# A change to a kernel

A Trainium2 kernel in raw Bass. Each change is traced through the code before it is run; then its result is given, and at the end why.

## The inputs

From the reference program:

~~~python
D_MODEL = 1024
BATCH = 1
SEQ = 256
DEPTH = 2
N_META = 16
RWKV_HEAD_DIM = 64
RWKV_WIDTH = D_MODEL // 4
RWKV_HEADS = RWKV_WIDTH // RWKV_HEAD_DIM
DECAY_LORA = 32
AAA_LORA = 32
GATE_LORA = 64
DIFF_QK_DIM = 64
DIFF_V_DIM = 2 * DIFF_QK_DIM
DIFF_WIDTH = D_MODEL // 2
DIFF_HEADS = DIFF_WIDTH // DIFF_V_DIM
CONV_WIDTH = D_MODEL - RWKV_WIDTH - DIFF_WIDTH
CONV_K = 3
ROPE_THETA = 500000.0
ROPE_DIM = DIFF_QK_DIM // 4
Q_BLOCK = 128
D_FF = 2816
N_EXPERTS = 8
TOP_K = 2
MOE_BLOCK = 256
N_DENSE = (DEPTH + 1) // 2
N_MOE = DEPTH // 2
NORM_EPS = 1e-6
RWKV_GN_EPS = 64e-5
SUBLN_EPS = 1e-5
NEG_INF = -1e30
RWKV_COLS = 3 * RWKV_WIDTH + DECAY_LORA + AAA_LORA + GATE_LORA
DIFF_COLS = 2 * DIFF_HEADS * 2 * DIFF_QK_DIM + DIFF_HEADS * DIFF_V_DIM
CONV_COLS = 3 * CONV_WIDTH
IN_COLS = RWKV_COLS + DIFF_COLS + CONV_COLS
kernel_name = "hymba_rwkv7_diffattn_shortconv_moe"
~~~

The reference program's inputs, by name, type and shape:

~~~text
x: float32 [1, 256, 1024]
meta_tokens: float32 [16, 1024]
mix_norm_g: float32 [2, 1024]
w_in: float32 [2, 1024, 3200]
tm_mu: float32 [2, 896]
tm_w0: float32 [2, 256]
tm_w_decay_up: float32 [2, 32, 256]
tm_a0: float32 [2, 256]
tm_w_a_up: float32 [2, 32, 256]
tm_w_g_up: float32 [2, 64, 256]
tm_k_k: float32 [2, 256]
tm_k_a: float32 [2, 256]
tm_r_k: float32 [2, 4, 64]
tm_gn_g: float32 [2, 256]
tm_gn_b: float32 [2, 256]
da_q_norm_g: float32 [2, 64]
da_k_norm_g: float32 [2, 64]
da_lambda_q1: float32 [2, 64]
da_lambda_k1: float32 [2, 64]
da_lambda_q2: float32 [2, 64]
da_lambda_k2: float32 [2, 64]
da_subln_g: float32 [2, 128]
sc_conv_w: float32 [2, 3, 256]
w_out: float32 [2, 1024, 1024]
ffn_norm_g: float32 [2, 1024]
ffn_w_gate: float32 [1, 1024, 2816]
ffn_w_up: float32 [1, 1024, 2816]
ffn_w_down: float32 [1, 2816, 1024]
router_w: float32 [1, 1024, 8]
moe_w_gate: float32 [1, 8, 1024, 2816]
moe_w_up: float32 [1, 8, 1024, 2816]
moe_w_down: float32 [1, 8, 2816, 1024]
~~~

## The kernel

This version passes the check below. Parts that the changes do not touch are left out, as marked.

~~~python
import math
from collections import namedtuple
from contextlib import ExitStack
import numpy as np
import concourse.bass as bass
from concourse import mybir
F32 = mybir.dt.float32
F32R = mybir.dt.float32r
I32 = mybir.dt.int32
U32 = mybir.dt.uint32
ALU = mybir.AluOpType
ACT = mybir.ActivationFunctionType
AXX = mybir.AxisListType.X
P = 128
D = 1024
DC = D // P
SEQ = 256
META = 16
T = SEQ + META
TILES = [(0, 128), (128, 128), (256, 16)]
DEPTH = 2
HR, NR = 4, 64
RW = HR * NR
HD, DK = 4, 64
# ... lines 25 to 29 left out
NCH = IN_COLS // P
RWKV_CH, Q_CH, K_CH, V_CH, BG_CH, CG_CH, U_CH = 0, 7, 11, 15, 19, 21, 23
LAM_INIT = [0.8 - 0.6 * math.exp(-0.3 * i) for i in range(DEPTH)]
NORM_EPS, GN_EPS, SUB_EPS = 1e-6, 64e-5, 1e-5
CH = 32
NCHUNK = -(-T // CH)
E_HALF = math.exp(-0.5)
CAP = 96
# ... lines 38 to 41 left out
BIG_RING = 6
# ... lines 43 to 46 left out
(MIXG, FFNG, MU, W0, A0, KK, KA, RK, GNG, GNB, QG, KG, SUBG, CONV, LAMQ, LAMK) = (
    0, 8, 16, 23, 25, 27, 29, 31, 33, 35, 37, 38, 39, 40, 46, 47)
CONSTS = ["ident", "ones", "blk", "rope", "m16t", "m16", "moff", "m32s", "m32i", "causal", "tri"]
# ... lines 50 to 65 left out
    rope = np.zeros((P, P))
# ... lines 67 to 81 left out
def build(nc, A, out):
    ctx = ExitStack()
    with ctx:
# ... lines 85 to 88 left out
        ps = ctx.enter_context(nc.psum_tensor("ps", [P, 8, 512], F32))
        hT = sb("hT", [P, DC, T])
        hnT = sb("hnT", [P, DC, T])
# ... lines 92 to 97 left out
        C = namedtuple("Tables", CONSTS)(*(cst[:, P * k:P * k + P] for k in range(len(CONSTS))))
        o = P * len(CONSTS)
        cosT, sinT, resetT = (cst[:, o + k * T:o + (k + 1) * T] for k in range(3))
        iotaT = cst[:, o + 3 * T:o + 3 * T + wide]
        epsT = sb("epsT", [P, 3])
        msT = sb("msT", [P, 4 * T])
        rsT = sb("rsT", [P, 4 * T])
        small = sb("small", [P, 64])
        router = sb("router", [P, DC, NE])
        ARENA = 33216
        arena_at = nc.sbuf_base
        arena = sb("arena", [P, ARENA])
        used = [0]
        def carve(*shape):
            n = int(np.prod(shape))
            v = arena[:, used[0]:used[0] + n]
            used[0] += n
            assert used[0] <= ARENA, used[0]
            if len(shape) == 1:
                return v
            names = "abcd"[:len(shape)]
            return v.rearrange(f"p ({' '.join(names)}) -> p {' '.join(names)}",
                               **{n: s for n, s in zip(names, shape)})
        projT = carve(NCH, T + 2)
        sqT = carve(DC, T)
# ... lines 123 to 126 left out
        eT, cumT, PtT, AtT, KtT, KhT, aT, gT, kkT, bT, BtT, RtT, bonusT, kks = (carve(2, T) for _ in range(14))
        cvT = kks
        tokAV = carve(3, 2, 256)
        tokBK = carve(2, 2, 256)
        mark = used[0]
        m16, mt16, moff, m2, mt2, ntm, qm = (carve(4, P) for _ in range(7))
        rbm, rkm = ([carve(4, P), carve(4, P), carve(4, TILES[2][1])] for _ in range(2))
        wT = carve(2, T)
        nv = carve(256)
        zTok = carve(3, 256)
# ... lines 137 to 149 stand in the diff
            o = used[0]
            carve(int(np.prod(shape)))
            return nc.alloc_sbuf_tensor_at(name, [P, *shape], F32R, offset=arena_at + 4 * o)
        used[0] = 0
        big = carve(BIG_RING - SMALL_RING, SLOT)
        w_hi, w_lo = carve_parts("w_hi", PARTS, SLOT), carve_parts("w_lo", PARTS, SLOT)
        mark = used[0]
# ... lines 157 to 160 left out
        used[0] = mark
# ... lines 162 to 167 left out
        hnTok = carve(3, D)
# ... lines 169 to 178 left out
        stat = sb("stat", [P, 2, 6])
# ... lines 180 to 220 left out
        S = sems(
# ... lines 222 to 227 left out
            "tok_mm", "tok_ready", "mat_mm", "mat_ev", "lvl_mm", "lvl_act", "lvl_dve", "q1_ready",
# ... lines 229 to 235 stand in the diff
            "hi_ready", "lo_ready", "parts_used", "xd_hi_ready", "xd_lo_ready",
# ... lines 237 to 252 left out
        def vc(l, k, n=1):
            return vcol[:, l * ROWS + k:l * ROWS + k + n]
        def bc(ap, n):
            return ap.unsqueeze(1).broadcast_to([ap.shape[0], n, ap.shape[1]])
        def tail(ap, n):
            return ap.unsqueeze(len(ap.shape)).broadcast_to(list(ap.shape) + [n])
        def cur(c0, n=1):
            return projT[:, c0:c0 + n, 2:T + 2]
        def prev(c0, k, n=1):
# ... lines 262 to 268 stand in the diff
            sp.dma_start(cst[:], A["consts"]).then_inc(S.consts_in, 16)
            sp.dma_start(xTok[0:META, 0, :], A["meta_tokens"]).then_inc(S.x_in, 16)
            sp.dma_start(xTok[META:P, 0, :], A["x"][0, 0:P - META, :]).then_inc(S.x_in, 16)
            sp.dma_start(xTok[:, 1, :], A["x"][0, P - META:2 * P - META, :]).then_inc(S.x_in, 16)
            sp.dma_start(xTok[0:META, 2, :], A["x"][0, 2 * P - META:SEQ, :]).then_inc(S.x_in, 16)
            k = 0
            for stage in (mixer_loads(0),
                          ffn_loads(A["ffn_w_gate"][0], A["ffn_w_up"][0], A["ffn_w_down"][0]),
                          mixer_loads(1)):
                for src, width in stage:
# ... lines 279 to 283 left out
                    dst = slot(s)[:, 0:width].rearrange("p (c n) -> p c n", c=src.shape[1])
                    sp.dma_start(dst, src).then_inc(loaded[s], 16)
                    k += 1
            def item_loads(i, expert, first, end):
                pieces = list(ffn_loads(*(A[n][0, expert] for n in ("moe_w_gate", "moe_w_up", "moe_w_down"))))
                for j in range(first, end):
# ... lines 290 to 293 left out
                    dst = slot(j % BIG_RING).rearrange("p (c n) -> p c n", c=src.shape[1])
# ... lines 295 to 309 left out
            for i, (dst, rows) in enumerate(((out[0, 0:P - META, :], (META, P)),
                                             (out[0, P - META:2 * P - META, :], (0, P)),
# ... lines 312 to 318 stand in the diff
            done = [0]
            def step(ins):
# ... lines 321 to 326 stand in the diff
                pool.wait_ge(S.h_ready, DC * (2 * l + 1))
                pool.memset(projT[:, :, 0:2], 0.0).then_inc(S.pads_zero, 1)
                pool.wait_ge(S.pads_zero, l + 1)
                pool.wait_ge(S.proj_act, 13 * l + 4)
# ... lines 331 to 336 stand in the diff
                for j in range(3):
                    for c in range(2):
                        ins = pool.tensor_scalar((cvT if j else oT[:, 6:8, :])[:, c, :], prev(CG_CH + c, 2 - j)[:, 0, :],
                                                 vc(l, CONV + 2 * j + c), None, ALU.mult)
                        if c == 1:
                            step(ins)
# ... lines 343 to 352 stand in the diff
                b = l * ROWS
# ... lines 354 to 383 left out
            def root(banks, n, scale, eps):
                act.activation(msT[:, 0:n * T].rearrange("p (c t) -> p c t", c=n), ps[:, banks:banks + n, 0:T],
                               ACT.Sqrt, scale=scale, bias=epsT[:, eps:eps + 1]).then_inc(S.root_ready, 1)
# ... lines 387 to 394 left out
            def rwkv_lora_out(l):
                act.wait_ge(S.vhalf_ready, DEPTH)
                for k, dst in ((0, eT), (1, aT)):
                    act.wait_ge(S.lora_mm, 3 * l + k + 1)
                    for p in range(2):
                        act.activation(dst[:, p, :], ps[:, 2 + 2 * k + p, 0:T], ACT.Tanh, scale=0.5,
                                       bias=vhalf[:, l, 2 * k + p:2 * k + p + 1]).then_inc(S.lora_out, 1)
                act.wait_ge(S.lora_mm, 3 * l + 3)
                act.activation(gT, ps[:, 6:8, 0:T], ACT.Copy).then_inc(S.lora_out, 1)
            def rwkv_exp(l):
                act.wait_ge(S.decay_ready, l + 1)
                act.activation(PtT, cumT, ACT.Exp, scale=-1.0).then_inc(S.exp_ready, 1)
                act.activation(AtT, AtT, ACT.Exp, scale=-1.0).then_inc(S.exp_ready, 1)
                act.activation(KtT, cumT, ACT.Exp).then_inc(S.exp_ready, 1)
                act.activation(KhT[:, :, 0:256], KhT[:, :, 0:256], ACT.Exp).then_inc(S.exp_ready, 1)
# ... lines 410 to 416 stand in the diff
                                       ACT.Copy).then_inc(S.tok_ready, 1)
            def rwkv_levels(l, i):
                t0, n = TILES[i]
                g = 3 * l + i
                at = lvl(LVM, l, i)
                def copy(dst, bank, need):
# ... lines 423 to 480 stand in the diff
                act.wait_ge(loaded[slot_no], value)
                if parts is not None:
                    act.wait_ge(S.parts_used, parts)
                act.activation(w_hi[:, g % PARTS, :], slot(slot_no), ACT.Copy).then_inc(S.hi_ready, 1)
# ... lines 485 to 487 left out
            for l in range(DEPTH):
# ... lines 489 to 496 left out
                for n in range(0, NCH, 2):
                    act.wait_ge(S.proj_mm, NCH * l + n + 1)
                    act.activation(projT[:, n, 2:T + 2], ps[:, 0, 0:T], ACT.Copy).then_inc(S.proj_act, 1)
# ... lines 500 to 503 left out
                    if n == 16:
# ... lines 505 to 515 stand in the diff
                    norm_root(1)
                    dense_high(1)
                    dense_high(2)
                    for c in range(DC):
                        act.wait_ge(S.hn_ready, DC + c + 1)
                        act.activation(xd_hi[:, c, :], hnT[:, c, :], ACT.Copy).then_inc(S.xd_hi_ready, 1)
# ... lines 522 to 565 left out
            with act.Fori(0, n_items) as i:
                for j in range(FFNN):
# ... lines 568 to 578 left out
                    if j % 2 and 1 <= s <= FC // 2:
                        act.wait_ge(S.ht_mm, i * (FC // 2) + s)
                        act.activation(hm_hi[:, 2 * s - 2:2 * s, :],
                                       ps[:, 4 + (s - 1) % 2, 0:2 * CAP].rearrange("p (c t) -> p c t", c=2),
                                       ACT.Copy).then_inc(S.hm_hi_ready, 1)
                act.wait_ge(S.parts_used, i * FFNN + 2 * FFNN)
                for z in range(2):
                    act.activation(y_hi[0:CAP, 512 * z:512 * z + 512], ps[0:CAP, 6 + z, :], ACT.Copy,
                                   scale=gslot[0:CAP, :]).then_inc(S.y_hi_ready, 1)
                item_high(i + 1, PARTS - 1)
                gathered_high(i + 1)
# ... lines 590 to 596 stand in the diff
            def step(ins):
                done[0] += 1
                ins.then_inc(S.dve_chain, 1)
                dve.wait_ge(S.dve_chain, done[0])
            def inverse(k, n):
                dve.wait_ge(S.root_ready, k)
                dve.reciprocal(rsT[:, 0:n * T], msT[:, 0:n * T]).then_inc(S.rs_ready, 1)
                dve.wait_ge(S.rs_ready, k)
            def rs(n):
                return rsT[:, 0:n * T].rearrange("p (c t) -> p c t", c=n)
# ... lines 607 to 615 left out
            R, K, V = hxT[:, 0:2, :], hxT[:, 2:4, :], hxT[:, 4:6, :]
# ... lines 617 to 679 left out
            def masked(dst, bank, mask, n):
                for q in range(2):
                    ins = dve.tensor_tensor(dst[0:n, q::2, 0:n],
                                            ps[0:n, bank + q, 0:256].rearrange("p (a t) -> p a t", a=2)[:, :, 0:n],
                                            bc(mask[0:n, 0:n], 2), ALU.mult)
                ins.then_inc(S.mat_ev, 1)
# ... lines 686 to 706 stand in the diff
                    if have:
# ... lines 708 to 721 stand in the diff
                    i, r, n = c // 4, CH * (c % 4), min(CH, T - CH * c)
                    if c == 0:
                        dve.tensor_copy(uTok[0:n, 0, :], zTok[0:n, 0, :]).then_inc(S.u_ready, 1)
                    else:
                        dve.wait_ge(S.u_mm, 8 * l + c)
# ... lines 727 to 738 stand in the diff
                    else:
                        step(dve.tensor_tensor(pst, stT[:, c], tail(PtT[:, :, CH * c + CH - 1], NR), ALU.mult))
# ... lines 741 to 773 stand in the diff
# ... lines 774 to 776 left out
                    dve.wait_ge(S.p_ready, 24 * l + 2 * u + 2)
# ... lines 778 to 782 left out
                    dve.scalar_tensor_tensor(out=pd[0:n, b, 0:m], in0=prob[0:n, b, 0, 0:m], scalar=stat[0:n, b, 2:3],
                                             in1=scaled[0:n, 0:m], op0=ALU.mult,
                                             op1=ALU.subtract).then_inc(S.pd_ready, 1)
                def turned(u):
# ... lines 787 to 807 stand in the diff
# ... lines 808 to 830 left out
            for l in range(DEPTH):
                norm(2 * l, MIXG)
                for n in range(1, NCH, 2):
# ... lines 834 to 845 stand in the diff
# ... lines 846 to 939 left out
            with dve.Fori(0, n_items) as i:
# ... lines 941 to 963 left out
                for c in range(DC):
                    dve.wait_ge(S.scat_mm, DC * i + (c + 1))
                    dve.tensor_tensor(hT[:, c, :], ps[:, c % 4, 0:T], hT[:, c, :], ALU.add).then_inc(S.h_item, 1)
# ... lines 967 to 973 stand in the diff
# ... lines 974 to 1011 left out
            def head_sums(bank, x, signal):
                for p in range(x.shape[1]):
                    ins = mm(ps[:, bank + p, 0:T], C.blk, x[:, p, :], start=True, stop=True)
                ins.then_inc(signal, 1)
            def token_rows(l):
# ... lines 1017 to 1023 stand in the diff
                            pe.wait_ge(S.tok_ready, 5 * l + k - 1)
                        for j, z in enumerate((x, y)):
                            for p in range(2):
                                ins = pe.transpose(ps[0:n, bank, 256 * j + P * p:256 * j + P * p + P],
                                                   z[:, p, t0:t0 + n], C.ident)
                        ins.then_inc(S.tok_mm, 1)
                        k += 1
            def matrices(l, i):
                t0, n = TILES[i]
                g = 3 * l + i
                lm, la, ld = lvl(LVM, l, i), lvl(LVA, l, i), lvl(LVD, l, i)
                def products(bank, x, y):
                    for p in range(2):
                        for q in range(2):
                            ins = mm(ps[0:n, bank + q, P * p:P * p + n], x[64 * q:64 * q + 64, p, t0:t0 + n],
                                     y[64 * q:64 * q + 64, p, t0:t0 + n], start=True, stop=True)
                    ins.then_inc(S.mat_mm, 1)
                def quad(bank, x, y):
# ... lines 1042 to 1086 stand in the diff
                             start=True, stop=True)
                ins.then_inc(S.wt_mm, 1)
                for h in range(4):
# ... lines 1090 to 1122 stand in the diff
                    p, q = h // 2, 64 * (h % 2)
                    for i, (t0, n) in enumerate(TILES):
                        mm(ps[q:q + 64, 4 + h, t0:t0 + n], tokAV[0:n, i, 1, 64 * h:64 * h + 64], rkm[i][0:n, h, 0:n],
                           start=i == 0, stop=False, skip_group_check=True)
                        mm(ps[q:q + 64, 4 + h, t0:t0 + n], uTok[0:n, i, 64 * h:64 * h + 64], rbm[i][0:n, h, 0:n],
                           start=False, stop=False, skip_group_check=True)
                    for c in range(1, NCHUNK):
# ... lines 1130 to 1171 stand in the diff
                    h, i = u // 3, u % 3
                    t0, n = TILES[i]
                    pe.wait_ge(S.pd_ready, 12 * l + u + 1)
                    if u:
# ... lines 1176 to 1199 stand in the diff
                ins.then_inc(S.ob_mm, 1)
            def project_out(l):
                pe.wait_ge(S.oa_ready, l + 1)
# ... lines 1203 to 1236 left out
            for l in range(DEPTH):
                if l:
                    norm_sum(2 * l)
                for n in range(NCH):
# ... lines 1241 to 1245 left out
                    if n == 15:
                        pe.wait_ge(S.kk_sq, l + 1)
                        pe.wait_ge(S.lora_out, 5 * l + 5)
                        head_sums(2, kks, S.kk_mm)
                    if n == 19:
# ... lines 1251 to 1261 stand in the diff
                    for j in range(2 * (FC // 2)):
# ... lines 1263 to 1405 left out
~~~

## The check

Each version is built for the chip and then run in the instruction-level simulator with its race detector on. The run must end, and the outputs must be finite and agree with the reference within bounds. A version can fail by a data race, a semaphore race, a deadlock, NaN or inf, wrong values, a read of memory that it has not written, or a refusal by the build. The simulator fills memory that was never written with NaN and refuses most reads of bytes that still belong to an earlier tile.

## Change 1, to the kernel above

~~~diff
--- before.py
+++ after.py
@@ -137,13 +137,13 @@
         uTok = carve(3, 256)
         stT = carve(NCHUNK, 2, NR)
         pst = carve(2, NR)
-        used[0] = mark
-        vTok = carve(3, 512)
-        prob = carve(2, 2, T)
-        pd = carve(2, T)
-        scaled = carve(T)
-        pT = carve(2, 3, T)
-        oat = carve(4, T)
+        vTok = arena[:, 0:3 * 512].rearrange("p (i n) -> p i n", i=3)
+        assert 3 * 512 <= 7 * (T + 2)
+        prob = sqT[:, 4:8, :].rearrange("p (b c) t -> p b c t", b=2)
+        pd = arena[:, V_CH * (T + 2):V_CH * (T + 2) + 2 * T].rearrange("p (b t) -> p b t", b=2)
+        oat = hnT[:, 0:4, :]
+        pT = hnT[:, 4:7, :]
+        scaled = hnT[:, 7, :]
         used[0] = mark
         xTok = carve(3, D)
         def carve_parts(name, *shape):
@@ -229,7 +229,7 @@
             "wt_mm", "wt_act", "nv_ready",
             "u_mm", "u_ready", "st_mm", "st_ready", "y_mm", "y_sb",
             "gn_mm", "gn_cent", "gn_sq", "oa_ready", "oc_ready",
-            "qk_sq", "qk_mm", "qg_ready", "qcos_ready", "rot_mm", "qk_ready",
+            "qk_sq", "qk_mm", "qg_ready", "qcos_ready", "rot_mm", "rot_read", "qk_ready",
             "vt_mm", "vt_ready", "lam_prod", "lam_mm", "lam_exp",
             "sc_mm", "mx_ready", "p_ready", "pd_ready", "pt_mm", "pt_ready", "o_mm", "o_sb", "osq_ready",
             "ob_mm", "ob_ready", "wout_mm",
@@ -262,7 +262,12 @@
             return projT[:, c0:c0 + n, 2 - k:T + 2 - k]
         def lvl(per_tile, l, i):
             return (2 * per_tile[0] + per_tile[1]) * l + per_tile[0] * i
+        def together(one, other):
+            going = [one, other]
+            while going:
+                going = [g for g in going if next(g, "end") != "end"]
         LVM, LVA, LVD = (11, 8), (6, 5), (5, 3)
+        HALVES = 6
         NORMS = 7
         @block.sync
         def _(sp):
@@ -312,7 +317,7 @@
                                              (out[0, 2 * P - META:SEQ, :], (0, META)))):
                 sp.wait_ge(S.out_act, i + 1)
                 sp.wait_ge(S.out_dve, i + 1)
-                sp.dma_start(dst, xTok[rows[0]:rows[1], i, :]).then_inc(S.out_stored, 16)
+                sp.dma_start(dst, hnTok[rows[0]:rows[1], i, :]).then_inc(S.out_stored, 16)
             sp.wait_ge(S.out_stored, 48)
         @block.gpsimd
         def _(pool):
@@ -321,6 +326,10 @@
                 done[0] += 1
                 ins.then_inc(S.pool_chain, 1)
                 pool.wait_ge(S.pool_chain, done[0])
+            def qk_cosine(l, k):
+                pool.wait_ge(S.qg_ready, 8 * l + 4 * k + 4)
+                pool.tensor_tensor(cur(Q_CH + 4 * k, 4), hnT[:, 4 * k:4 * k + 4, :], bc(cosT, 4),
+                                   ALU.mult).then_inc(S.qcos_ready, 1)
             for k, eps in enumerate((NORM_EPS, GN_EPS, SUB_EPS)):
                 pool.memset(epsT[:, k:k + 1], eps).then_inc(S.eps_set, 1)
             for l in range(DEPTH):
@@ -331,6 +340,7 @@
                 pool.wait_ge(S.proj_dve, 12 * l + 3)
                 pool.tensor_tensor(sqT[:, 0:7, :], prev(RWKV_CH, 1, 7), cur(RWKV_CH, 7),
                                    ALU.subtract).then_inc(S.shift_d, 1)
+                qk_cosine(l, 0)
                 pool.wait_ge(S.proj_act, 13 * l + 13)
                 pool.wait_ge(S.proj_dve, 12 * l + 12)
                 step(pool.tensor_tensor(cur(CG_CH, 2), cur(CG_CH, 2), cur(U_CH, 2), ALU.mult))
@@ -343,10 +353,7 @@
                     if j:
                         step(pool.tensor_tensor(oT[:, 6:8, :], oT[:, 6:8, :], cvT, ALU.add))
                 pool.tensor_tensor(oT[:, 6:8, :], oT[:, 6:8, :], cur(BG_CH, 2), ALU.mult).then_inc(S.oc_ready, 1)
-                for c in range(2):
-                    pool.wait_ge(S.qg_ready, 8 * l + 4 * c + 4)
-                    pool.tensor_tensor(cur(Q_CH + 4 * c, 4), hnT[:, 4 * c:4 * c + 4, :], bc(cosT, 4),
-                                       ALU.mult).then_inc(S.qcos_ready, 1)
+                qk_cosine(l, 1)
         @block.scalar
         def _(act):
             def params(q, l):
@@ -410,7 +417,7 @@
             def rwkv_tok(l):
                 k = 0
                 for i, (t0, n) in enumerate(TILES):
-                    for bank, dst in ((2, tokAV), (3, tokBK))[:2 if i < 2 else 1]:
+                    for bank, dst in ((4, tokAV), (5, tokBK))[:2 if i < 2 else 1]:
                         k += 1
                         act.wait_ge(S.tok_mm, 5 * l + k)
                         act.activation(dst[0:n, i], ps[0:n, bank, :].rearrange("p (a b) -> p a b", a=2),
@@ -423,58 +430,91 @@
                     act.wait_ge(S.lvl_mm, at + need)
                     act.activation(dst[0:n, :, 0:n], ps[0:n, bank, :].rearrange("p (h t) -> p h t", h=4)[:, :, 0:n],
                                    ACT.Copy).then_inc(S.lvl_act, 1)
+                yield
                 copy(mt2, 4, 1)
                 copy(m2, 5, 2)
+                yield
                 act.wait_ge(S.q1_ready, g + 1)
                 copy(mt16, 4, 4)
                 copy(m16, 5, 5)
+                yield
                 copy(m2, 5, 7)
+                yield
+                yield
                 if i < 2:
                     copy(mt2, 4, 9)
+                yield
+                yield
                 act.wait_ge(S.wt_mm, 3 * g + 1)
                 act.activation(wT[:, :, t0:t0 + n], ps[:, 4, 0:256].rearrange("p (a t) -> p a t", a=2)[:, :, 0:n],
                                ACT.Copy).then_inc(S.wt_act, 1)
+                yield
                 act.wait_ge(S.wt_mm, 3 * g + 3)
                 act.activation(zTok[0:n, i], ps[0:n, 6, 0:256], ACT.Copy).then_inc(S.wt_act, 1)
+                yield
+            def rwkv(l):
+                rwkv_tok(l)
+                yield
+                for i in range(3):
+                    yield from rwkv_levels(l, i)
+                for c in range(NCHUNK + 4):
+                    yield
+                yield from group_norm(l)
             def group_norm(l):
                 act.wait_ge(S.y_mm, l + 1)
                 act.activation(eT[0:64], ps[0:64, 4:8:2, 0:T], ACT.Copy).then_inc(S.y_sb, 1)
                 act.activation(eT[64:128], ps[64:128, 5:8:2, 0:T], ACT.Copy).then_inc(S.y_sb, 1)
+                yield
                 act.wait_ge(S.gn_cent, l + 1)
                 act.activation(cumT, eT, ACT.Square).then_inc(S.gn_sq, 1)
+                yield
                 act.wait_ge(S.gn_mm, 2 * l + 2)
-                root(2, 2, 1.0 / NR, 1)
+                act.wait_ge(S.rs_ready, NORMS * l + 4)
+                root(6, 2, 1.0 / NR, 1)
+                yield
             def attention(l):
-                for k in range(2):
+                def squares_gains(k):
                     act.activation(sqT[:, 4 * k:4 * k + 4, :], cur(Q_CH + 4 * k, 4), ACT.Square).then_inc(S.qk_sq, 1)
-                for k, g in ((0, QG), (1, KG)):
                     for c in range(4):
                         act.activation(hnT[:, 4 * k + c, :], cur(Q_CH + 4 * k + c)[:, 0, :], ACT.Copy,
-                                       scale=vc(l, g)).then_inc(S.qg_ready, 1)
+                                       scale=vc(l, (QG, KG)[k])).then_inc(S.qg_ready, 1)
+                squares_gains(0)
+                yield
                 for i, (t0, n) in enumerate(TILES):
                     act.wait_ge(S.vt_mm, 3 * l + i + 1)
-                    act.activation(vTok[0:n, i], ps[0:n, 6, :], ACT.Copy).then_inc(S.vt_ready, 1)
+                    act.activation(vTok[0:n, i], ps[0:n, i, :], ACT.Copy).then_inc(S.vt_ready, 1)
+                yield
                 for k in range(2):
                     act.wait_ge(S.qk_mm, 2 * l + k + 1)
-                    act.wait_ge(S.rs_ready, NORMS * l + 3 + k)
-                    root(4 * k, 4, 1.0 / DK, 0)
-                for u in range(12):
-                    h, i = u // 3, u % 3
+                    act.wait_ge(S.rs_ready, NORMS * l + 2 + k)
+                    root(0, 4, 1.0 / DK, 0)
+                    yield
+                    if k == 0:
+                        squares_gains(1)
+                    yield
+                    for c in range(4):
+                        yield
+                for u in range(14):
+                    i = u % 3
                     t0, n = TILES[i]
                     b, m = u % 2, t0 + n
-                    act.wait_ge(S.mx_ready, 12 * l + u + 1)
-                    for c in range(2):
-                        act.activation(prob[0:n, b, c, 0:m], ps[0:n, 2 * b + c, 0:m], ACT.Exp, scale=DK ** -0.5,
-                                       bias=stat[0:n, b, c:c + 1],
-                                       accum_out=stat[0:n, b, 2 + c:3 + c]).then_inc(S.p_ready, 1)
-                    if i == 0 and h:
-                        output(l, h - 1)
-                output(l, 3)
+                    if u < 12:
+                        act.wait_ge(S.mx_ready, 12 * l + u + 1)
+                        for c in range(2):
+                            act.activation(prob[0:n, b, c, 0:m], ps[0:n, c, 0:m], ACT.Exp, scale=DK ** -0.5,
+                                           bias=stat[0:n, b, c:c + 1],
+                                           accum_out=stat[0:n, b, 2 + c:3 + c]).then_inc(S.p_ready, 1)
+                    if u >= 4 and u % 3 == 1:
+                        output(l, u // 3 - 1)
+                    yield
+                    yield
+            def attention_norm(l):
                 act.wait_ge(S.ob_mm, l + 1)
+                act.wait_ge(S.rs_ready, NORMS * l + 5)
                 root(0, 4, 1.0 / P, 2)
             def output(l, h):
                 act.wait_ge(S.o_mm, 4 * l + h + 1)
-                act.activation(oat[:, h, :], ps[:, 7, 0:T], ACT.Copy).then_inc(S.o_sb, 1)
+                act.activation(oat[:, h, :], ps[:, 3, 0:T], ACT.Copy).then_inc(S.o_sb, 1)
                 act.wait_ge(S.o_sb, 4 * l + h + 1)
                 act.activation(sqT[:, h, :], oat[:, h, :], ACT.Square).then_inc(S.osq_ready, 1)
             def high(g, slot_no, value, parts):
@@ -505,11 +545,8 @@
                         rwkv_exp(l)
                         act.wait_ge(S.kk_max, l + 1)
                         act.activation(msT[:, 0:2 * T], msT[:, 0:2 * T], ACT.Sqrt).then_inc(S.root_ready, 1)
-                rwkv_tok(l)
-                for i in range(3):
-                    rwkv_levels(l, i)
-                group_norm(l)
-                attention(l)
+                together(rwkv(l), attention(l))
+                attention_norm(l)
                 squares(2 * l + 1)
                 if l == 0:
                     dense_high(0)
@@ -590,7 +627,7 @@
                 slots_turned(i + 1)
             for i, (t0, n) in enumerate(TILES):
                 act.wait_ge(S.out_mm, 2 * i + 1)
-                act.activation(xTok[0:n, i, 0:512], ps[0:n, 2 * (i % 2), :], ACT.Copy).then_inc(S.out_act, 1)
+                act.activation(hnTok[0:n, i, 0:512], ps[0:n, 2 * (i % 2), :], ACT.Copy).then_inc(S.out_act, 1)
         @block.vector
         def _(dve):
             done = [0]
@@ -686,21 +723,24 @@
             def matrices(l, i):
                 n = TILES[i][1]
                 g = 3 * l + i
-                at = 5 * g
+                at = (2 + HALVES) * g
+                def half(k):
+                    dst, mask = ((ntm, C.m32s), (rbm[i], C.m32i), (rkm[i], C.m32i))[k // 2]
+                    dve.wait_ge(S.mat_mm, at + 3 + k)
+                    dve.tensor_tensor(dst[0:n, k % 2::2, 0:n],
+                                      ps[0:n, 7, 0:256].rearrange("p (a t) -> p a t", a=2)[:, :, 0:n],
+                                      bc(mask[0:n, 0:n], 2), ALU.mult).then_inc(S.mat_ev, 1)
                 dve.wait_ge(S.mat_mm, at + 1)
-                masked(mt16, 2, C.m16t, n)
+                masked(mt16, 4, C.m16t, n)
                 dve.wait_ge(S.mat_mm, at + 2)
-                masked(m16, 4, C.m16, n)
-                masked(moff, 4, C.moff, n)
-                dve.wait_ge(S.mat_ev, 6 * g + 1)
+                masked(m16, 6, C.m16, n)
+                masked(moff, 6, C.moff, n)
+                yield
+                dve.wait_ge(S.mat_ev, (3 + HALVES) * g + 1)
                 dve.tensor_tensor(qm[0:n, :, 0:n], mt16[0:n, :, 0:n], bc(C.ident[0:n, 0:n], 4),
                                   ALU.add).then_inc(S.q1_ready, 1)
-                dve.wait_ge(S.mat_mm, at + 3)
-                masked(ntm, 6, C.m32s, n)
-                dve.wait_ge(S.mat_mm, at + 4)
-                masked(rbm[i], 2, C.m32i, n)
-                dve.wait_ge(S.mat_mm, at + 5)
-                masked(rkm[i], 2, C.m32i, n)
+                half(0)
+                yield
                 lm, ld = lvl(LVM, l, i), lvl(LVD, l, i)
                 def add_to_q(need, have):
                     dve.wait_ge(S.lvl_mm, lm + need)
@@ -708,14 +748,35 @@
                         dve.wait_ge(S.lvl_dve, ld + have)
                     dve.tensor_tensor(qm[0:n, :, 0:n], quad(6, n), qm[0:n, :, 0:n], ALU.add).then_inc(S.lvl_dve, 1)
                 add_to_q(3, 0)
+                half(1)
+                yield
                 add_to_q(6, 1)
+                half(2)
+                yield
                 add_to_q(8, 2)
+                half(3)
+                yield
                 if i < 2:
                     dve.wait_ge(S.lvl_mm, lm + 10)
                     dve.tensor_copy(m16[0:n, :, 0:n], quad(5, n)).then_inc(S.lvl_dve, 1)
+                half(4)
+                yield
+                if i < 2:
                     add_to_q(11, 3)
+                half(5)
+                yield
                 dve.wait_ge(S.wt_mm, 3 * g + 2)
                 dve.tensor_copy(nv[0:n, :], ps[0:n, 5, 0:256]).then_inc(S.nv_ready, 1)
+                yield
+                yield
+            def rwkv(l):
+                yield
+                for i in range(3):
+                    yield from matrices(l, i)
+                yield from chain(l)
+                for h in range(4):
+                    yield
+                yield from group_norm(l)
             def chain(l):
                 dve.wait_ge(S.wt_act, 6 * l + 6)
                 for c in range(NCHUNK):
@@ -727,12 +788,13 @@
                         for q in range(2):
                             u, z = (x[r:r + n, i, :].rearrange("p (a q v) -> p q a v", q=2, v=NR)[:, q]
                                     for x in (uTok, zTok))
-                            ins = dve.tensor_tensor(u, ps[r:r + n, 2 + q, 0:128].rearrange("p (a v) -> p a v", a=2), z,
+                            ins = dve.tensor_tensor(u, ps[r:r + n, 4 + q, 0:128].rearrange("p (a v) -> p a v", a=2), z,
                                                     ALU.add)
                         ins.then_inc(S.u_ready, 1)
                     if c == NCHUNK - 1:
+                        yield
                         break
-                    new = ps[:, 0, 0:2 * NR].rearrange("p (a v) -> p a v", a=2)
+                    new = ps[:, 6, 0:2 * NR].rearrange("p (a v) -> p a v", a=2)
                     if c == 0:
                         dve.wait_ge(S.st_mm, 8 * l + 1)
                         dve.tensor_copy(stT[:, 1], new).then_inc(S.st_ready, 1)
@@ -741,33 +803,55 @@
                         dve.wait_ge(S.st_mm, 8 * l + c + 1)
                         dve.tensor_tensor(stT[:, c + 1], new, pst, ALU.add).then_inc(S.st_ready, 1)
                     dve.wait_ge(S.st_ready, 8 * l + c + 1)
+                    yield
             def group_norm(l):
                 dve.wait_ge(S.gn_mm, 2 * l + 1)
-                dve.scalar_tensor_tensor(out=eT, in0=ps[:, 0:2, 0:T], scalar=-1.0 / NR, in1=eT, op0=ALU.mult,
+                dve.scalar_tensor_tensor(out=eT, in0=ps[:, 4:6, 0:T], scalar=-1.0 / NR, in1=eT, op0=ALU.mult,
                                          op1=ALU.add).then_inc(S.gn_cent, 1)
-                inverse(NORMS * l + 3, 2)
+                yield
+                yield
+                inverse(NORMS * l + 5, 2)
                 step(dve.tensor_tensor(eT, eT, rs(2), ALU.mult))
                 for p in range(2):
                     step(dve.tensor_scalar(eT[:, p, :], eT[:, p, :], vc(l, GNG + p), vc(l, GNB + p), ALU.mult, ALU.add))
                 step(dve.tensor_tensor(eT, eT, bonusT, ALU.add))
                 dve.tensor_tensor(oT[:, 0:2, :], eT, gT, ALU.mult).then_inc(S.oa_ready, 1)
-            def qk_norm_rope(l):
+                yield
+            def qk_norm_rope(l, k):
+                x = cur(Q_CH + 4 * k, 4)
+                y = hnT[:, 4 * k:4 * k + 4, :]
+                dve.wait_ge(S.rot_mm, 2 * l + k + 1)
+                dve.tensor_tensor(y, ps[:, 0:4, 0:T], bc(sinT, 4), ALU.mult).then_inc(S.rot_read, 1)
+                dve.wait_ge(S.rot_read, 2 * l + k + 1)
+                dve.wait_ge(S.qcos_ready, 2 * l + k + 1)
+                step(dve.tensor_tensor(x, x, y, ALU.add))
+                yield
+                dve.wait_ge(S.root_ready, NORMS * l + 3 + k)
+                for c in range(4):
+                    ins = dve.reciprocal(rsT[:, c * T:c * T + T], msT[:, c * T:c * T + T])
+                    if c < 3:
+                        step(ins)
+                    else:
+                        ins.then_inc(S.rs_ready, 1)
+                        dve.wait_ge(S.rs_ready, NORMS * l + 3 + k)
+                    ins = dve.tensor_tensor(x[:, c, :], x[:, c, :], rsT[:, c * T:c * T + T], ALU.mult)
+                    if c == 3:
+                        ins.then_inc(S.qk_ready, 1)
+                    yield
+            def attention(l):
+                yield
+                yield
                 for k in range(2):
-                    x = cur(Q_CH + 4 * k, 4)
-                    y = hnT[:, 4 * k:4 * k + 4, :]
-                    dve.wait_ge(S.rot_mm, 2 * l + k + 1)
-                    dve.wait_ge(S.qcos_ready, 2 * l + k + 1)
-                    step(dve.tensor_tensor(y, ps[:, 4 * k:4 * k + 4, 0:T], bc(sinT, 4), ALU.mult))
-                    step(dve.tensor_tensor(x, x, y, ALU.add))
-                    inverse(NORMS * l + 4 + k, 4)
-                    dve.tensor_tensor(x, x, rs(4), ALU.mult).then_inc(S.qk_ready, 1)
+                    yield
+                    yield from qk_norm_rope(l, k)
+                yield from softmax(l)
             def softmax(l):
                 def maxima(u):
                     i = u % 3
                     t0, n = TILES[i]
                     b, m = u % 2, t0 + n
                     dve.wait_ge(S.sc_mm, 12 * l + u + 1)
-                    step(dve.tensor_reduce(stat[0:n, b, 4:6], ps[0:n, 2 * b:2 * b + 2, 0:m], AXX, ALU.max))
+                    step(dve.tensor_reduce(stat[0:n, b, 4:6], ps[0:n, 0:2, 0:m], AXX, ALU.max))
                     dve.tensor_scalar(stat[0:n, b, 0:2], stat[0:n, b, 4:6], -DK ** -0.5, None,
                                       ALU.mult).then_inc(S.mx_ready, 1)
                 def difference(u):
@@ -787,21 +871,24 @@
                     h, i = u // 3, u % 3
                     t0, n = TILES[i]
                     dve.wait_ge(S.pt_mm, 12 * l + u + 1)
-                    if i == 0 and h >= 2:
-                        dve.wait_ge(S.o_mm, 4 * l + h - 1)
+                    if i == 0 and h >= 1:
+                        dve.wait_ge(S.o_mm, 4 * l + h)
                     w = min(i + 1, 2)
-                    ins = dve.tensor_copy(pT[:, h % 2, 0:w, t0:t0 + n],
-                                          ps[:, 6, :].rearrange("p (k t) -> p k t", t=P)[:, 0:w, 0:n])
+                    ins = dve.tensor_copy(pT[:, 0:w, t0:t0 + n],
+                                          ps[:, 2, :].rearrange("p (k t) -> p k t", t=P)[:, 0:w, 0:n])
                     if i == 2:
-                        ins = dve.tensor_copy(pT[0:n, h % 2, 2, t0:t0 + n], ps[0:n, 6, 2 * P:2 * P + n])
+                        ins = dve.tensor_copy(pT[0:n, 2, t0:t0 + n], ps[0:n, 2, 2 * P:2 * P + n])
                     ins.then_inc(S.pt_ready, 1)
                 for u in range(14):
+                    if u >= 2:
+                        turned(u - 2)
                     if u < 12:
                         maxima(u)
+                    yield
                     if 1 <= u < 13:
                         difference(u - 1)
-                    if u >= 2:
-                        turned(u - 2)
+                    yield
+            def attention_norm(l):
                 inverse(NORMS * l + 6, 4)
                 dve.scalar_tensor_tensor(out=oT[:, 2:6, :], in0=oat, scalar=small[:, 8 + l:9 + l], in1=rs(4),
                                          op0=ALU.mult, op1=ALU.mult).then_inc(S.ob_ready, 1)
@@ -834,12 +921,8 @@
                     dve.wait_ge(S.proj_mm, NCH * l + n + 1)
                     dve.tensor_copy(projT[:, n, 2:T + 2], ps[:, 1, 0:T]).then_inc(S.proj_dve, 1)
                     prep(l, n)
-                for i in range(3):
-                    matrices(l, i)
-                chain(l)
-                group_norm(l)
-                qk_norm_rope(l)
-                softmax(l)
+                together(rwkv(l), attention(l))
+                attention_norm(l)
                 for c in range(DC):
                     dve.wait_ge(S.wout_mm, DC * l + c + 1)
                     dve.tensor_tensor(hT[:, c, :], ps[:, c % 2, 0:T], hT[:, c, :], ALU.add).then_inc(S.h_ready, 1)
@@ -967,7 +1050,7 @@
                 slot_gates(i + 1)
             for i, (t0, n) in enumerate(TILES):
                 dve.wait_ge(S.out_mm, 2 * i + 2)
-                dve.tensor_copy(xTok[0:n, i, 512:1024], ps[0:n, 2 * (i % 2) + 1, :]).then_inc(S.out_dve, 1)
+                dve.tensor_copy(hnTok[0:n, i, 512:1024], ps[0:n, 2 * (i % 2) + 1, :]).then_inc(S.out_dve, 1)
         @block.tensor
         def _(pe):
             mm = pe.matmul
@@ -1017,7 +1100,7 @@
                 V = hxT[:, 4:6, :]
                 k = 0
                 for i, (t0, n) in enumerate(TILES):
-                    for bank, (x, y) in ((2, (AtT, V)), (3, (bT, KhT)))[:2 if i < 2 else 1]:
+                    for bank, (x, y) in ((4, (AtT, V)), (5, (bT, KhT)))[:2 if i < 2 else 1]:
                         if k == 0:
                             pe.wait_ge(S.til_ready, 6 * l + 6)
                         if i:
@@ -1042,45 +1125,62 @@
                     for h in range(4):
                         ins = mm(ps[0:n, bank, P * h:P * h + n], x[0:n, h, 0:n], y[0:n, h, 0:n], start=True, stop=True)
                     ins.then_inc(S.lvl_mm, 1)
-                pe.wait_ge(S.tok_ready, 5 * l + 5)
+                def half(k):
+                    x, y = ((KtT, AtT), (BtT, RtT), (KtT, RtT))[k // 2]
+                    q = k % 2
+                    pe.wait_ge(S.mat_ev, (3 + HALVES) * g + 3 + k)
+                    for p in range(2):
+                        ins = mm(ps[0:n, 7, P * p:P * p + n], x[64 * q:64 * q + 64, p, t0:t0 + n],
+                                 y[64 * q:64 * q + 64, p, t0:t0 + n], start=True, stop=True)
+                    ins.then_inc(S.mat_mm, 1)
                 if i:
                     pe.wait_ge(S.wt_act, 2 * g)
-                    pe.wait_ge(S.mat_ev, 6 * g)
+                    pe.wait_ge(S.mat_ev, (3 + HALVES) * g)
                     pe.wait_ge(S.nv_ready, g)
-                products(2, BtT, AtT)
-                products(4, AtT, BtT)
-                products(6, KtT, AtT)
-                pe.wait_ge(S.mat_ev, 6 * g + 1)
-                products(2, BtT, RtT)
-                pe.wait_ge(S.mat_ev, 6 * g + 3)
+                else:
+                    pe.wait_ge(S.tok_ready, 5 * l + 5)
+                products(4, BtT, AtT)
+                products(6, AtT, BtT)
+                yield
+                pe.wait_ge(S.mat_ev, (3 + HALVES) * g + 3)
                 quad(4, m16, mt16)
                 quad(5, mt16, m16)
-                pe.wait_ge(S.mat_ev, 6 * g + 5)
-                products(2, KtT, RtT)
+                half(0)
+                yield
                 pe.wait_ge(S.q1_ready, g + 1)
                 pe.wait_ge(S.lvl_act, la + 2)
                 quad(6, m2, qm)
                 quad(4, m2, mt2)
                 quad(5, mt2, m2)
+                half(1)
+                yield
                 pe.wait_ge(S.lvl_act, la + 4)
                 pe.wait_ge(S.lvl_dve, ld + 1)
                 quad(6, m16, qm)
                 quad(5, mt16, m16)
+                half(2)
+                yield
                 pe.wait_ge(S.lvl_act, la + 5)
                 pe.wait_ge(S.lvl_dve, ld + 2)
                 quad(6, m2, qm)
+                half(3)
+                yield
+                pe.wait_ge(S.lvl_dve, ld + 3)
                 if i < 2:
-                    pe.wait_ge(S.lvl_dve, ld + 3)
                     for h in range(4):
                         ins = pe.transpose(ps[0:n, 4, P * h:P * h + n], qm[0:n, h, 0:n], C.ident[0:n, 0:n])
                     ins.then_inc(S.lvl_mm, 1)
                     quad(5, moff, qm)
+                half(4)
+                yield
+                if i < 2:
                     pe.wait_ge(S.lvl_act, la + 6)
                     pe.wait_ge(S.lvl_dve, ld + 4)
                     quad(6, mt2, m16)
+                half(5)
+                yield
+                if i < 2:
                     pe.wait_ge(S.lvl_dve, ld + 5)
-                else:
-                    pe.wait_ge(S.lvl_dve, ld + 3)
                 for h in range(4):
                     p, q = h // 2, 64 * (h % 2)
                     ins = mm(ps[q:q + 64, 4, P * p:P * p + n], tokAV[0:n, i, 0, 64 * h:64 * h + 64], qm[0:n, h, 0:n],
@@ -1090,33 +1190,38 @@
                     ins = mm(ps[0:n, 5, 64 * h:64 * h + 64], ntm[0:n, h, 0:n], tokAV[0:n, i, 1, 64 * h:64 * h + 64],
                              start=True, stop=True)
                 ins.then_inc(S.wt_mm, 1)
+                yield
                 pe.wait_ge(S.nv_ready, g + 1)
                 for h in range(4):
                     ins = mm(ps[0:n, 6, 64 * h:64 * h + 64], qm[0:n, h, 0:n], nv[0:n, 64 * h:64 * h + 64],
                              start=True, stop=True)
                 ins.then_inc(S.wt_mm, 1)
+                yield
             def chain(l):
+                pe.wait_ge(S.wt_act, 6 * l + 6)
                 for c in range(NCHUNK):
                     i, r, n = c // 4, CH * (c % 4), min(CH, T - CH * c)
                     if c:
                         pe.wait_ge(S.st_ready, 8 * l + c)
                         for h in range(4):
                             p, q = h // 2, 64 * (h % 2)
-                            ins = mm(ps[r:r + n, 2 + h % 2, 64 * p:64 * p + 64], wT[q:q + 64, p, CH * c:CH * c + n],
+                            ins = mm(ps[r:r + n, 4 + h % 2, 64 * p:64 * p + 64], wT[q:q + 64, p, CH * c:CH * c + n],
                                      stT[q:q + 64, c, p, :], start=True, stop=True)
                         ins.then_inc(S.u_mm, 1)
                     if c == NCHUNK - 1:
+                        yield
                         break
                     for h in range(4):
                         p, q = h // 2, 64 * (h % 2)
-                        mm(ps[q:q + 64, 0, 64 * p:64 * p + 64], tokBK[r:r + n, i, 1, 64 * h:64 * h + 64],
+                        mm(ps[q:q + 64, 6, 64 * p:64 * p + 64], tokBK[r:r + n, i, 1, 64 * h:64 * h + 64],
                            tokAV[r:r + n, i, 1, 64 * h:64 * h + 64], start=p == 0, stop=False, skip_group_check=True)
                     pe.wait_ge(S.u_ready, NCHUNK * l + c + 1)
                     for h in range(4):
                         p, q = h // 2, 64 * (h % 2)
-                        ins = mm(ps[q:q + 64, 0, 64 * p:64 * p + 64], tokBK[r:r + n, i, 0, 64 * h:64 * h + 64],
+                        ins = mm(ps[q:q + 64, 6, 64 * p:64 * p + 64], tokBK[r:r + n, i, 0, 64 * h:64 * h + 64],
                                  uTok[r:r + n, i, 64 * h:64 * h + 64], start=False, stop=True, skip_group_check=True)
                     ins.then_inc(S.st_mm, 1)
+                    yield
             def outputs(l):
                 pe.wait_ge(S.u_ready, NCHUNK * (l + 1))
                 for h in range(4):
@@ -1130,42 +1235,57 @@
                         t0, n = CH * c, min(CH, T - CH * c)
                         ins = mm(ps[q:q + 64, 4 + h, t0:t0 + n], stT[q:q + 64, c, p, :], RtT[q:q + 64, p, t0:t0 + n],
                                  start=False, stop=True, skip_group_check=True)
-                ins.then_inc(S.y_mm, 1)
+                    if h == 3:
+                        ins.then_inc(S.y_mm, 1)
+                    yield
                 pe.wait_ge(S.y_sb, 2 * l + 2)
-                head_sums(0, eT, S.gn_mm)
+                head_sums(4, eT, S.gn_mm)
+                yield
                 pe.wait_ge(S.gn_sq, l + 1)
-                head_sums(2, cumT, S.gn_mm)
+                head_sums(6, cumT, S.gn_mm)
+                yield
+                yield
+            def rwkv(l):
+                token_rows(l)
+                yield
+                for i in range(3):
+                    yield from matrices(l, i)
+                yield from chain(l)
+                yield from outputs(l)
             def attention(l):
+                yield
                 for i, (t0, n) in enumerate(TILES):
-                    if i:
-                        pe.wait_ge(S.vt_ready, 3 * l + i)
-                    else:
-                        pe.wait_ge(S.oa_ready, l + 1)
                     for h in range(4):
-                        ins = pe.transpose(ps[0:n, 6, P * h:P * h + P], cur(V_CH + h)[:, 0, t0:t0 + n], C.ident)
+                        ins = pe.transpose(ps[0:n, i, P * h:P * h + P], cur(V_CH + h)[:, 0, t0:t0 + n], C.ident)
                     ins.then_inc(S.vt_mm, 1)
+                yield
                 for k in range(2):
                     pe.wait_ge(S.qk_sq, 2 * l + k + 1)
-                    if k:
+                    if k == 0:
                         pe.wait_ge(S.vt_ready, 3 * l + 3)
-                    head_sums(4 * k, sqT[:, 4 * k:4 * k + 4, :], S.qk_mm)
-                for k in range(2):
+                    else:
+                        pe.wait_ge(S.rot_read, 2 * l + 1)
+                    head_sums(0, sqT[:, 4 * k:4 * k + 4, :], S.qk_mm)
+                    yield
                     pe.wait_ge(S.qg_ready, 8 * l + 4 * k + 4)
-                    pe.wait_ge(S.root_ready, NORMS * l + 4 + k)
+                    pe.wait_ge(S.root_ready, NORMS * l + 3 + k)
                     for c in range(4):
-                        ins = mm(ps[:, 4 * k + c, 0:T], C.rope, hnT[:, 4 * k + c, :], start=True, stop=True)
+                        ins = mm(ps[:, c, 0:T], C.rope, hnT[:, 4 * k + c, :], start=True, stop=True)
                     ins.then_inc(S.rot_mm, 1)
+                    yield
+                    for c in range(4):
+                        yield
                 def scores(u):
                     h, i = u // 3, u % 3
                     t0, n = TILES[i]
                     b, m = u % 2, t0 + n
-                    if u >= 2:
-                        pe.wait_ge(S.p_ready, 24 * l + 2 * u - 2)
+                    if u >= 1:
+                        pe.wait_ge(S.p_ready, 24 * l + 2 * u)
                     for c in range(2):
                         q = 64 * c
-                        mm(ps[0:n, 2 * b + c, 0:m], projT[q:q + 64, Q_CH + h, 2 + t0:2 + t0 + n],
+                        mm(ps[0:n, c, 0:m], projT[q:q + 64, Q_CH + h, 2 + t0:2 + t0 + n],
                            projT[q:q + 64, K_CH + h, 2:2 + m], start=True, stop=False, skip_group_check=True)
-                        ins = mm(ps[0:n, 2 * b + c, t0:m], C.ident[0:n, 0:n], C.causal[0:n, 0:n],
+                        ins = mm(ps[0:n, c, t0:m], C.ident[0:n, 0:n], C.causal[0:n, 0:n],
                                  start=False, stop=True, skip_group_check=True)
                     ins.then_inc(S.sc_mm, 1)
                 def turn(u):
@@ -1176,24 +1296,27 @@
                         pe.wait_ge(S.pt_ready, 12 * l + u)
                     for k in range(i + 1):
                         k0, kn = TILES[k]
-                        ins = pe.transpose(ps[0:kn, 6, P * k:P * k + n], pd[0:n, u % 2, k0:k0 + kn], C.ident[0:n, 0:n])
+                        ins = pe.transpose(ps[0:kn, 2, P * k:P * k + n], pd[0:n, u % 2, k0:k0 + kn], C.ident[0:n, 0:n])
                     ins.then_inc(S.pt_mm, 1)
                 def values(h):
                     pe.wait_ge(S.pt_ready, 12 * l + 3 * h + 3)
                     if h:
                         pe.wait_ge(S.o_sb, 4 * l + h)
                     for k, (k0, kn) in enumerate(TILES):
-                        ins = mm(ps[:, 7, k0:T], vTok[0:kn, k, P * h:P * h + P], pT[0:kn, h % 2, k, k0:T],
+                        ins = mm(ps[:, 3, k0:T], vTok[0:kn, k, P * h:P * h + P], pT[0:kn, k, k0:T],
                                  start=k == 0, stop=k == 2, skip_group_check=True)
                     ins.then_inc(S.o_mm, 1)
                 pe.wait_ge(S.qk_ready, 2 * l + 2)
                 for u in range(14):
                     if u < 12:
                         scores(u)
+                    if u >= 4 and u % 3 == 1:
+                        values(u // 3 - 1)
+                    yield
                     if 1 <= u < 13:
                         turn(u - 1)
-                    if u >= 3 and u % 3 == 1:
-                        values(u // 3 - 1)
+                    yield
+            def attention_norm(l):
                 pe.wait_ge(S.osq_ready, 4 * l + 4)
                 for h in range(4):
                     ins = mm(ps[:, h, 0:T], C.ones, sqT[:, h, :], start=True, stop=True)
@@ -1251,11 +1374,8 @@
                         pe.wait_ge(S.bonus_pre, l + 1)
                         head_sums(4, bonusT, S.bonus_mm)
                 token_rows(l)
-                for i in range(3):
-                    matrices(l, i)
-                chain(l)
-                outputs(l)
-                attention(l)
+                together(rwkv(l), attention(l))
+                attention_norm(l)
                 project_out(l)
                 norm_sum(2 * l + 1)
                 if l == 0:
~~~

### Trace

1. Hunks in order.
- Carves: `vTok` moves to arena words 0..1535 (projT channels 0-5), `prob` to `sqT[:, 4:8]`, `pd` to the V channels, `oat`/`pT`/`scaled` to hnT 0-3, 4-6, 7.
- Semaphore list: `rot_read` added. Helpers: `together`, `HALVES = 6`.
- Sync: output stores read `hnTok` instead of `xTok`.
- Pool: `qk_cosine` split; half 0 runs before the conv, half 1 after it.
- Scalar: token copies use banks 4/5; levels, group norm and attention become generators; attention uses banks 0-3; final copies go to `hnTok`.
- Vector: `half(k)` on bank 7, `mat_ev` 9 per tile, `mat_mm` 8 per tile, chain banks 4/5/6, gn banks 4-5, rope and softmax in pieces, `hnTok`.
- Tensor: the same banks; `rwkv(l)` and `attention(l)` generators; the main loop calls `together`.

2. Carves. vTok needs 1536 words; 7 * 274 = 1918, so it stays within the RWKV channels. Are those still read? Pool's shift (`prev(RWKV_CH, 1, 7)`, `cur(RWKV_CH, 7)`) comes before the tilded operands are made; the link from `shift_d` to `til_ready` is left out. `pd` overwrites V channels 15-16; the first difference follows `sc_mm`, which PE issues after `qk_ready`, and its earlier wait `vt_ready` 3l+3 means the V transposes finished. `prob` (sqT 4-7) is written after `mx_ready`, so after `qk_mm` of k=1 consumed the K squares. `oat` and `pT` in hnT are first written after `qk_ready`, and the rope products have then been read. These close.

3. Pool. `qk_cosine(l, 0)` waits `qg_ready` 8l+4 ahead of the conv. Could that block? ACT raises it in `squares_gains(0)`, after `rwkv_tok`, which needs PE's token rows. The conv's signal `oc_ready` belongs to the output projection, after attention. `qk_cosine(l, 1)` waits 8l+8, raised after root k=0, which needs only `qk_mm` 2l+1 and `rs_ready` 7l+2. No cycle in the printed lines.

4. Root numbering. Per layer: 1 mixer norm, 2 kk, 3 and 4 q and k, 5 group norm, 6 attention, 7 ffn. ACT's q root waits `rs_ready` 7l+2, k waits 7l+3, group norm waits 7l+4, attention norm 7l+5. DVE uses `root_ready` 7l+3+k, then `inverse(NORMS * l + 5, 2)`, then 6. In rounds, q and k are done by about round 15, while group norm follows 27 matrix rounds and the chain. Consistent.

5. Matrix counts. PE per tile: two products plus six halves = 8 `mat_mm`; DVE waits `at + 1`, `at + 2`, `at + 3 + k` with `at = 8g`. `mat_ev` per tile: mt16, m16, moff, six halves = 9. `half(0)` on PE waits 9g+3, after moff; `half(5)` waits 9g+8, after DVE's half 4. The next tile waits `(3 + HALVES) * g`, all evacuations. Each side yields 9 times per tile. Bank 7 is only reused after its DVE read. This closes.

6. Attention banks. V transposes write banks 0, 1, 2 with no wait of their own. Is ACT's last projection copy from bank 0 finished? In the round before, PE passed `pe.wait_ge(S.tok_ready, 5 * l + 5)` in `matrices(l, 0)`, and ACT's projection copies precede its token copies. DVE's bank 1 read is behind its `til_ready`, unless a left-out line says otherwise. Scores for u >= 1 wait `p_ready` 24l+2u, both exps of u-1. `values(h)` waits `o_sb` 4l+h and writes bank 3. DVE's rope read of banks 0-3 signals `rot_read` before the k=1 sums. Closes.

7. Chain and outputs. Bank 6 state: the next chunk's write waits `st_ready` 8l+c. Banks 4/5 for u: the chunk's `st_ready` comes after DVE's u reads in order. Outputs wait `u_ready` 9(l+1), then write 4-7. Head sums into 4-5 wait `y_sb` 2l+2; into 6-7 wait `gn_sq`. Closes.

8. Who calls `token_rows(l)` on PE? The new generator begins
`def rwkv(l): token_rows(l); yield`
while the last hunk shows, as unchanged context,
`token_rows(l)`
followed by `together(rwkv(l), attention(l))`. The removed block is only the matrices loop, chain, outputs and attention. So PE runs token_rows twice per layer. On ACT the sole call sits inside `rwkv(l)`: the old `rwkv_tok(l)` was deleted there. The question is whether the second run is merely redundant work.

9. First call, l=0. k=0: bank 4, after `til_ready` 6. k=1: bank 5. i=1, k=2: waits `tok_ready` 1, bank 4. k=3: waits 2, bank 5. i=2, k=4: waits 3, bank 4, raising `tok_mm` to 5. After this call PE has observed only three ACT copies. ACT's fourth copy reads bank 5 after `tok_mm` 4; its fifth reads bank 4 after `tok_mm` 5.

10. Second call, l=0, k restarts at 0. The wait on `til_ready` 6 passes. `if i:` is false for i=0, so no `tok_ready` wait. PE transposes into `ps[0:128, 4, 0:512]` at once. ACT's fifth copy reads `ps[0:16, 4, :]`, and may start only when the fifth `tok_mm` arrived, which is the instruction just before this write on PE. Does anything stand between? The next PE wait on `tok_ready` 5 is in `matrices(l, 0)`, after both calls. ACT's read needs only count 5, and PE's write needs nothing from ACT. Likewise second-call k=1 writes bank 5 without waiting for ACT's fourth copy. The bytes overlap in partitions 0-15, and the Trainium skill's PSUM page says a TensorE write and a ScalarE read on one bank and quadrant must be separated by a semaphore, since hardware does not arbitrate.

11. Later consequence. `tok_mm` ends layer 0 at 10, so in layer 1 ACT's waits 6..10 are already met and it copies banks 4/5 before layer 1's transposes. That would be a further race or stale values, but it comes later. PE has already passed the second call's waits in the first call, and the repeat otherwise only adds to `tok_mm`, so the duplicate does not cause a hang.

12. Final stores. `hnTok` is written by ACT and DVE, then read after `out_act` and `out_dve`; its earlier readers are in left-out lines.

13. Ranking. The duplicated `token_rows(l)` is met first, in layer 0, on every schedule: the write to bank 4 and ACT's fifth copy have no ordering edge. The layer-1 early copies rank second. The forecast is a data race in PSUM bank 4 (bank 5 likewise) between the repeated PE transposes and ScalarE's token copies.

Verdict before the run: it fails with a data race (chance of passing: 3 in 100).

### Result

The version failed with a data race.

~~~text
PsumBankConflict: PSUM bank conflict (core 0): PE WRITE(ps) and the earlier Activation READ(ps) both use PSUM bank 5, partitions 0-31, and nothing orders them: the earlier instruction is Activation instruction #79 and engine PE is only synchronized with Activation instructions through #78.
Prior Instruction I-896 : ACT Activation wait:S[tok_mm]>=4 out=[dt.float32@arena_set+23298:[[33216, 128], [1, 512]]] in=[dt.float32@ps_set+2560:[[4096, 128], [1, 512]], 0, 1, 0] func=ActivationFunctionType.Copy  update:S[tok_ready]++1
Current Instruction I-3841 :  PE Matmult out=[dt.float32@ps_set+2560:[[4096, 128], [1, 128]]] in=[dt.float32@cst_set:[[2512, 128], [1, 128]], dt.float32@arena_set+18530:[[33216, 128], [1, 128]]] start_tensor_calc=True stop_tensor_calc=True is_transpose=True tile_size=(128, 128) tile_position=(0, 0) 
~~~

## Trying a fix

Step 10 found it: the second `token_rows(l)` writes bank 5 (offset 2560), waiting for nothing after Activation #78, while #79, the `tok_mm` 4 copy, reads it. Additionally, `qk_norm_rope` overwrites `y` before its `qcos_ready` wait, although Pool's `qk_cosine` reads those `hnT` bytes.

~~~diff
--- before.py
+++ after.py
@@ -822,7 +822,7 @@
                 y = hnT[:, 4 * k:4 * k + 4, :]
                 dve.wait_ge(S.rot_mm, 2 * l + k + 1)
+                dve.wait_ge(S.qcos_ready, 2 * l + k + 1)
                 dve.tensor_tensor(y, ps[:, 0:4, 0:T], bc(sinT, 4), ALU.mult).then_inc(S.rot_read, 1)
                 dve.wait_ge(S.rot_read, 2 * l + k + 1)
-                dve.wait_ge(S.qcos_ready, 2 * l + k + 1)
                 step(dve.tensor_tensor(x, x, y, ALU.add))
                 yield
@@ -1374,5 +1374,4 @@
                         pe.wait_ge(S.bonus_pre, l + 1)
                         head_sums(4, bonusT, S.bonus_mm)
-                token_rows(l)
                 together(rwkv(l), attention(l))
                 attention_norm(l)
~~~

One `token_rows(l)` per layer raises `tok_mm` five times, matching the five ACT copies, and `matrices(l, 0)` then waits for all of them. The earlier `qcos_ready` wait orders Pool's read before the write of `y`; Pool's cosine needs no `rot_read` of the same half, so no cycle appears. The remaining risk is a fault in left-out lines, or another overlap of the moved `hnT` and `projT` views that the first stop hid. Chance of passing: 80 in 100.

The patched version passed the check.

The pass confirms that the two hunks together suffice in the simulator; the patched version was not run on a chip. The second hunk, which drops the outer `token_rows(l)`, cures the reported race and keeps the interleaving; dropping the call inside `rwkv(l)` would likely do as well. The first hunk puts back the order between Pool's read of `hnT` and DVE's write of it. No run tested it alone, so its need rests on the code.

## Why change 1 failed

By the Trainium skill's PSUM page, a TensorE write and a ScalarE read of one bank and quadrant must be ordered; hardware does not arbitrate, so a chip could report a collision, and the copy could take tile 0's rows (not run). One call with its `tok_ready` waits, and the wait for `tok_ready` 5l+5 in `matrices(l, 0)` behind it, protected this. The second rule: a write must be ordered after other engines' reads of the bytes it replaces; `rot_mm` covers PE's, and `qcos_ready`, formerly waited first, covers Pool's.

The trace in hindsight. The forecast of a data race was right, and steps 8 to 10 decided it. Step 13 put bank 4 with the fifth copy in front; the run stopped at step 10's other pair, though the bank 4 pair also lacks an edge by the code.

Step 6 is false in "In the round before": `token_rows` fills round 1, so `matrices(l, 0)` waits `tok_ready` in round 2, the same round as the V transposes and ahead of them.

The trace missed the rope fault: steps 3 and 6 check Pool's waits and the PSUM banks, but no step sets DVE's write of `hnT` against Pool's read of it ahead of `qcos_ready`.

Step 11's second fault, `tok_mm` at 10 after layer 0, holds by count; the patched version lacks it, with 5 raised per layer. Steps 2, 6 and 12 lean on left-out lines.

To carry over. When straight-line calls move into a generator or wrapper, check on each engine that the old call went away, and replay a repeated producer from its first trip against the consumer's last reads of the same memory. When a wait moves down past a write, check which engine's accesses it protected.
